# A change to a kernel

A Trainium2 kernel in raw Bass. Each change is traced through the code before it is run; then its result is given, and at the end why.

## The inputs

From the reference program:

~~~python
D_MODEL = 1024
BATCH = 1
SEQ = 256
DEPTH = 2
N_MIXERS = 2
HEAD_DIM = 64
N_HEADS = D_MODEL // HEAD_DIM
N_RWKV = (DEPTH + 1) // 2
N_MOBA = DEPTH // 2
DECAY_LORA = max(32, int(round(1.8 * D_MODEL ** 0.5 / 32)) * 32)
AAA_LORA = max(32, int(round(1.8 * D_MODEL ** 0.5 / 32)) * 32)
GATE_LORA = max(32, int(round(0.6 * D_MODEL ** 0.8 / 32)) * 32)
GN_EPS = HEAD_DIM * 1e-5
MOBA_BLOCK = 256
MOBA_TOPK = 3
Q_CHUNK = 128
ROPE_THETA = 10000.0
D_FF = -(-8 * D_MODEL // (3 * 256)) * 256
ALPHA = (2 * DEPTH) ** 0.25
BETA = (8 * DEPTH) ** -0.25
LN_EPS = 1e-5
DEPTH_2 = 1
N_MEM = 256
D_MIX = D_MODEL
ML_HEADS = 4
ML_DH = D_MIX // 2 // ML_HEADS
ML_W = ML_HEADS * ML_DH
ML_CHUNK = 64
CONV_W = 4
FX_HEADS = 8
FX_DH = (D_MIX - ML_W) // FX_HEADS
FX_W = FX_HEADS * FX_DH
Q_BLOCK = 128
X_HEADS = 4
X_DH = D_MODEL // X_HEADS
D_FF_2 = 4 * D_MODEL
EPS = 1e-6
IN_SIZES = (2 * ML_W, ML_W, ML_W, ML_HEADS, ML_HEADS, FX_W, FX_W, FX_W, FX_HEADS)
def setup_inputs(seed=0):
    out = dict(first_inputs(seed))
    for name, value in second_inputs(seed + 1).items():
        if name != "x":
            out[name + "_2"] = value
    return out
def setup_inputs(seed=0):
    import zlib
    import numpy as np
    out = dict(_drawn_inputs(seed))
    spreads = {}
    factors = {'rwkv_w1': 7.351,
     'rwkv_w2': 7.217,
     'rwkv_a0': 5.047,
     'rwkv_k_k': 7.266,
     'rwkv_k_a': 4.284,
     'rwkv_gn_g': 4.895,
     'rwkv_gn_b': 7.794,
     'ml_conv_b_2': 8.0,
     'ml_b_i_2': 64.0,
     'ml_b_f_2': 31.176,
     'fx_b_f_2': 26.648,
     'ln_x_2': 5.053,
     'ln_mem_2': 3.577}
    for name, (base, spread) in spreads.items():
        noise = np.random.default_rng([zlib.crc32(name.encode()), seed]).standard_normal(out[name].shape)
        drawn = base * np.exp(spread * noise) if base else spread * noise
        out[name] = __import__('jax').numpy.asarray(drawn.astype(out[name].dtype))
    for name, factor in factors.items():
        out[name] = (out[name] * factor).astype(out[name].dtype)
    return out
~~~

## The kernel

This version passes the check below. Parts that the changes do not touch are left out, as marked.

~~~python
from contextlib import ExitStack
import numpy as np
import concourse.bass as bass
from concourse import mybir
F32 = mybir.dt.float32
F32R = mybir.dt.float32r
ALU = mybir.AluOpType
ACT = mybir.ActivationFunctionType
AX_X = mybir.AxisListType.X
P = 128
T = 256
TT = T // P
C = 1024
KT = C // P
HD = 64
NEG = -1.0e30
# ... lines 17 to 24 left out
LORA = 64
# ... lines 26 to 29 left out
HB = 64
NL = 6
def constants():
# ... lines 33 to 51 left out
    low = np.where(j <= i, 0.0, NEG)
    c["causal"] = np.concatenate([low, np.zeros((P, P)), low], axis=1)
# ... lines 54 to 101 left out
for _name, _n in PARAMS:
    PCOL[_name] = sum(n for _, n in PARAMS[:len(PCOL)])
N_PARAMS = sum(n for _, n in PARAMS)
# ... lines 105 to 120 left out
LORA_B = GLORA - P
GB = 3 * LORA_B
RS = 44
def build(nc, d, out, upto=99):
    plan, first = weight_plan()
    n_slabs = len(plan)
    with ExitStack() as ctx:
        def sb(name, shape, dt=F32, where=None):
            return (where or ctx).enter_context(nc.sbuf_tensor(name, shape, dt))
        def sem(name):
            return ctx.enter_context(nc.semaphore(name))
        ps = ctx.enter_context(nc.psum_tensor("ps", [P, 8, 512], F32))
# ... lines 133 to 148 left out
        mx = sb("mx", [P, 8])
        sm = sb("sm", [P, 8])
        rs = sb("rs", [P, 8])
        ident = base_c[:, 0:P]
        causal = base_c[:, P:4 * P]
        with ExitStack() as a_rw:
            ar = sb("ar", [P, KT, TT, 2, P], where=a_rw)
            k_fm, r_fm = (ar[:, :, :, n, :].rearrange("p a t c -> p (a t) c") for n in range(2))
            rk_sel = sb("rk_sel", [P, KT, 2], where=a_rw)
            one_less_ka = sb("one_less_ka", [P, KT], where=a_rw)
            v_tm = sb("v_tm", [P, TT, C], where=a_rw)
            cols_r, n_r = const_columns("rwkv")
            rw_c = sb("rw_c", [P, n_r], where=a_rw)
            lora_wa = sb("lora_wa", [2 * LORA, T], where=a_rw)
            sw, av, kk = (sb(n, [P, 16, P], where=a_rw) for n in ("sw", "av", "kk"))
            sig_hi = sb("sig_hi", [P, T], F32R, a_rw)
            sig_b = sb("sig_b", [GB, T], F32R, a_rw)
            with ExitStack() as a:
                rx_hi = sb("rx_hi", [P, KT, T], F32R, a)
                rx_lo = sb("rx_lo", [P, KT, T], F32R, a)
                xt = sb("xt", [P, KT, T], where=a)
# ... lines 170 to 175 stand in the diff
            with ExitStack() as a:
                dd_m = [sb(f"dd_{n}", [P, TT, 2, 4, HB], where=a) for n in ("a", "b")]
                nt_m, w_m = (sb(n, [P, TT, 4, HB], where=a) for n in ("nt_m", "w_m"))
                off_m = [sb(f"off_{n}", [HB, TT, 4, HB], where=a) for n in ("a", "b")]
                rb = sb("rb", [P, 2, TT, 4, P], where=a)
                akrk_b = sb("akrk_b", [P, TT, 4, 2, P], where=a)
                g2_hi = sb("g2_hi", [P, 256], F32R, a)
                g2_lo = sb("g2_lo", [P, 256], F32R, a)
                gn_g = sb("gn_g", [P, 256], where=a)
                gn_b = sb("gn_b", [P, 256], where=a)
                cum, e_pos, e_neg, kmod = (sb(n, [P, 4, P], where=a) for n in ("cum", "e_pos", "e_neg", "kmod"))
                bk_tm = sb("bk_tm", [P, 2, 2, P], where=a)
                sig_lo = sb("sig_lo", [P, T], F32R, a)
# ... lines 189 to 195 stand in the diff
                bon = sb("bon", [P, 4, TT * 4], where=a)
                ymean, yvar, minus_half, yrs, last_mean, last_var, last_sd, last_rs = (sb(n, [P, TT * 4], where=a) for n in (
                    "ymean", "yvar", "minus_half", "yrs", "last_mean", "last_var", "last_sd", "last_rs"))
            g_sb, y_sq, y_fm, y_sb = (w_raw[:, 1, 512 * n:512 * n + 512].rearrange("p (a b) -> p a b", a=m)
                                for n, m in ((0, TT), (1, TT * 4), (2, 2), (3, TT * 4)))
            y_last = av[:, 0:4, :].rearrange("p a (b c) -> p (a b) c", c=HD)
            g2, g2b = (sw[:, n:n + 2, :].rearrange("p a b -> p (a b)") for n in (0, 2))
            sig_g, sig_g2 = sa_m[:, 0, :], sa_m[0:LORA_B, 1, :]
            y_last_sq = cum[:, :, :].rearrange("p a (b c) -> p (a b) c", c=HD)
            y_last_fm = kk[:, 0:4, :].rearrange("p (a b) c -> p a (b c)", a=2)
            g_last = kmod[:, :, :].rearrange("p (t a) c -> p t (a c)", t=TT)
            k_squared = rb[:, :, :, :, :].rearrange("p n t h c -> p (n t h) c")
            norm_k = akrk_b[:, :, :, :, :].rearrange("p t h s c -> p (t h s) c")
            akrk_m = (x_tm[:, :, :].rearrange("p t (h s c) -> p t h s c", h=4, s=2), akrk_b)
        def rc(name, lo=0, n=None):
            at, m = cols_r[name]
            return rw_c[:, at + lo:at + (n or m)]
        a_m = ctx.enter_context(ExitStack())
        x_hi = sb("x_hi", [P, KT, T], F32R, a_m)
        x_lo = sb("x_lo", [P, KT, T], F32R, a_m)
        xn = sb("xn", [P, TT, C], where=a_m)
        x_fm = sb("x_fm", [P, KT, T], where=a_m)
        gain = sb("gain", [P, 2, C], where=a_m)
# ... lines 219 to 225 stand in the diff
        gate_bi = sb("gate_bi", [36, 1], where=a_m)
        gate_hi, gate_lo = (mix_lo[:, n:n + 2, :].rearrange("p a b -> p (a b)")[:, 0:36 * KT].rearrange("p (k n) -> p k n", k=KT)
                            for n in (4, 6))
        gi_s, gst_s = mix_hi[:, 6, :], mix_hi[:, 7, :]
        with ExitStack() as a:
            hid = sb("hid", [P, 2, 512], where=a)
# ... lines 232 to 237 stand in the diff
            ma_vv = sb("ma_vv", [P, 2, TT, 256], where=a)
            ma_s = sb("ma_s", [P, 4, 3 * P], where=a)
            ma_p = sb("ma_p", [P, 4, 3 * P], where=a)
            ma_o = sb("ma_o", [P, 2, T], where=a)
            rope_c = sb("rope_c", [P, 2 * T], where=a)
        with ExitStack() as a:
            conv_out = sb("conv_out", [P, KT, T], where=a)
            ml_v = sb("ml_v", [P, TT, 512], where=a)
            ml_o = sb("ml_o", [P, TT, 512], where=a)
            fx_q = sb("fx_q", [P, 4, T], where=a)
            fx_k = sb("fx_k", [P, 4, T], where=a)
            fx_v = sb("fx_v", [P, TT, 512], where=a)
            se_s = sb("se_s", [P, 4, 3 * P], where=a)
            se_p = sb("se_p", [P, 4, 3 * P], where=a)
            bias = sb("bias", [P, 4, 3 * P], where=a)
            zf, za, ones_t, gi = (sb(n, [12, T], where=a) for n in ("zf", "za", "ones_t", "gi"))
            gst = sb("gst", [HD, T], where=a)
            tc = sb("tc", [P, TT, HD], where=a)
            em = sb("em", [P, 8], where=a)
            den = sb("den", [P, 8], where=a)
            ml_rs = sb("ml_rs", [P, 8], where=a)
            se_o = sb("se_o", [P, 2, T], where=a)
            factor_col, factor_dev = (sb(n, [P, TT], where=a) for n in ("factor_col", "factor_dev"))
            factor_wide = se_s[:, 0, 0:T].rearrange("p (t c) -> p t c", t=TT)
            factor_row = se_s[:, 1, 0:T]
            mem_tm = conv_out[:, :, :].rearrange("p (t a) c -> p t (a c)", t=TT)
            ml_z = fx_q[0:36, 0, :]
            ml_y = x_fm[:, 0:4, :].rearrange("p a (b c) -> p (a b) c", c=P)
            ml_sq = x_fm[:, 4:8, :].rearrange("p a (b c) -> p (a b) c", c=P)
        with ExitStack() as a:
            xq_fm = sb("xq_fm", [P, KT, T], where=a)
            cr_s = sb("cr_s", [P, 4, 512], where=a)
            cr_p = sb("cr_p", [P, 4, 512], where=a)
            cr_o = sb("cr_o", [P, 2, T], where=a)
            zero_m = sb("zero_m", [P, T], where=a)
        raw_loaded = [sem(f"raw_loaded{i}") for i in range(RAW)]
        hi_done, lo_done, slab_done = sem("hi_done"), sem("lo_done"), sem("slab_done")
        dve_step, act_step, pool_step = sem("dve_step"), sem("act_step"), sem("pool_step")
        consts_loaded, par_loaded, x_loaded, xt_loaded = (
# ... lines 277 to 283 stand in the diff
        def halves_first(w, m):
            return w.rearrange("p (k h m f) -> p k h m f", h=4, m=2, f=HD // 2)[:, :, :, m]
        def halves_placed(w, m):
            return w.rearrange("p (k m h f) -> p k m h f", m=2, h=4, f=HD // 2)[:, :, m]
        def wview(w, i, kind):
            v = w[:, i % WS, :]
            return v.rearrange("p (k n) -> p k n", k=8 if kind == "wide" else 2)
        pe_step = sem("pe_step")
        HEADS = [0, 2, 1, 3]
        mixed_ready, scaled_ready, mu_ready = sem("mixed_ready"), sem("scaled_ready"), sem("mu_ready")
        first_raw, first_hi, first_lo = sem("first_raw"), sem("first_hi"), sem("first_lo")
        gate1_loaded = sem("gate1_loaded")
        gate_hi_done, gate_lo_done, sig_hi_done, sig_lo_done = (
            sem(n) for n in ("gate_hi_done", "gate_lo_done", "sig_hi_done", "sig_lo_done"))
        mix_hi_done, mix_lo_done = sem("mix_hi_done"), sem("mix_lo_done")
        lora1_mm, lora1_out = sem("lora1_mm"), sem("lora1_out")
        proj_taken = sem("proj_taken")
        chain_ready, chain_taken = sem("chain_ready"), sem("chain_taken")
        side_ready, side_act, side_dve = sem("side_ready"), sem("side_act"), sem("side_dve")
        kk2_ready, rkr_ready, cum_ready, exp_done, prep_ready, growth_done, k_scale_ready = (
            sem(n) for n in ("kk2_ready", "rkr_ready", "cum_ready", "exp_done", "prep_ready", "growth_done", "k_scale_ready",))
        inv_ready = [sem(f"inv_ready{t}") for t in range(TT)]
# ... lines 306 to 310 left out
        rate_ready, rate_taken, norm_ready, norm_taken = (
            sem(n) for n in ("rate_ready", "rate_taken", "norm_ready", "norm_taken"))
# ... lines 313 to 320 left out
        RATE_BANKS = [(6, 7), (2, 3), (4, 0), (2, 3)]
# ... lines 322 to 353 left out
        def wait_side(eng, n):
            by_dve = side_order[n][1] in BY_DVE
            count = sum((k in BY_DVE) == by_dve for _, k in side_order[:n + 1])
# ... lines 357 to 432 left out
        def _(sp):
# ... lines 434 to 443 left out
            for n, k in enumerate((slice(0, KT // 2), slice(KT // 2, KT))):
                sp.dma_start(xt[:, k, :], d["xT"][:, k]).then_inc(xt_loaded[n], 16)
# ... lines 446 to 472 left out
            for n, (t, at) in enumerate(((0, slice(0, C)), (1, slice(0, 512)), (1, slice(512, C)))):
# ... lines 474 to 477 left out
        def _(act):
# ... lines 479 to 506 left out
            def scale(q, ks=slice(0, KT)):
# ... lines 508 to 512 left out
                for k in range(ks.start, ks.stop):
                    at = KT * MIXES[q][1] + k
                    nc.scalar.activation(mixed[:, q % 2, k, :], xt[:, k, :], ACT.Copy,
# ... lines 516 to 519 left out
            for n in range(2):
                act.wait_ge(xt_loaded[n], 16)
# ... lines 522 to 538 left out
            for n, w in enumerate(("w2", "a2")):
# ... lines 540 to 544 left out
            nc.scalar.activation(lora_wa[0:LORA, :], ps[0:LORA, 4, 0:T], ACT.Tanh)
            nc.scalar.copy(lora_wa[LORA:2 * LORA, :], ps[LORA:2 * LORA, 4, 0:T]).then_inc(lora1_out, 1)
# ... lines 547 to 567 left out
            def key_scale(g):
                act.wait_ge(rate_taken, 2 * g + 2)
# ... lines 570 to 572 left out
                for m in range(2):
                    ins = nc.scalar.activation(kmod[:, 2 * m:2 * m + 2, :], av[:, 4 * g + 2 * m:4 * g + 2 * m + 2, :], ACT.Identity,
# ... lines 575 to 577 left out
            def growth(g):
# ... lines 579 to 582 left out
                nc.scalar.activation(mid_plus[:, :], cum[:, :, P // 2 - 1], ACT.Copy, scale=DECAY)
                link(nc.scalar.activation(mid_minus[:, :], cum[:, :, P // 2 - 1], ACT.Copy, scale=-DECAY))
# ... lines 585 to 587 left out
            def decay(g):
# ... lines 589 to 593 left out
                for m in range(2):
                    nc.scalar.activation(sdec[:, g, m:m + 1], cum[:, 2 * m, P - 1:P], ACT.Exp, scale=-DECAY,
# ... lines 596 to 612 left out
            def take_rates(g):
                for q, (name, dst) in enumerate((("rwkv_w0", sw), ("rwkv_a0", av))):
# ... lines 615 to 619 left out
                    ins.then_inc(rate_taken, 1)
# ... lines 621 to 633 left out
                    ins = nc.scalar.copy((g_sb if g < 3 else g_last)[:, :, :], z.rearrange("p (a b) -> p a b", a=2))
                else:
                    f = slice(0, T) if g < 3 else tok(int(k == S_YU))
                    z = z.rearrange("p (a b) -> p a b", a=2)[:, :, f]
                    if g:
                        act.wait_ge(rwkv_lo_done, g)
                    nc.scalar.copy((y_fm if g < 3 else y_last_fm)[:, :, f], z)
                    ins = nc.scalar.copy(mix_hi[:, 2 * g:2 * g + 2, f], z)
                ins.then_inc(side_act, 1)
            def chain_step(g, k):
                z = chain_bank(g, k)
                low, high = slice(0, HB), slice(HB, P)
                if k in (C_U0, C_U1):
                    ins = nc.scalar.copy(u_m[low, :], z[low, 0:256])
                elif k in (C_V0, C_V1):
                    ins = nc.scalar.copy(u_m[high, :], z[high, 0:256])
                elif k in (C_SA0, C_SA1):
                    if (g, k) == (0, C_SA0):
                        act.wait_ge(sig_lo_done, 1)
                    ins = nc.scalar.copy(sa_m[low, k == C_SA1, :], z[low, 0:256])
                elif k in (C_SB0, C_SB1):
# ... lines 655 to 662 stand in the diff
                ins.then_inc(chain_taken, 1)
            def take_near(g):
                n = side_at(g, S_NT)
                act.wait_ge(side_ready, n + 1)
                nc.scalar.copy(nt_m[:, :, :, :].rearrange("p t h c -> p (t h c)"), ps[:, side_bank(n), :]).then_inc(side_act, 1)
            def take_turned(g, slot, t):
                act.wait_ge(inv_taken[t], SLOTS * g + slot + 1)
                nc.scalar.copy(by_bank(dd_m[g % 2][:, t, 1]), level_banks(t, 1)).then_inc(turned_taken[t], 1)
            def last_deviation(t):
                act.wait_ge(yvar_ready, 4 + t)
                at = slice(4 * t, 4 * t + 4)
                nc.scalar.activation(last_sd[:, at], last_var[:, at], ACT.Sqrt, bias=eps_c[:, 1:2], scale=1.0 / HD)\
                 .then_inc(ysd_ready, 1)
            def gate_high(g):
                if g:
                    act.wait_ge(side_ready, side_at(g - 1, S_G) + 1)
                act.wait_ge(gate_lora_loaded, 64 * (g + 1))
                nc.scalar.copy(g2_hi[:, :], g2)
                nc.scalar.copy(g2b_s[:, :], g2b[0:GB]).then_inc(gate_hi_done, 1)
            squares(0)
            for g in range(3):
# ... lines 684 to 775 left out
            def normalized(q, t, src):
# ... lines 777 to 781 left out
                else:
                    ins = nc.scalar.activation(xn[:, t, at], src[:, t, at], ACT.Copy, scale=rstd[:, t:t + 1])
                ins.then_inc(xn_act if t else xn0_ready, 1)
            def to_features(q, k):
                name, g_at, b_at, e, mean = NORMS[q]
                act.wait_ge(tr_ready, KT * FM_NORMS.index(q) + 2 * (k // 2) + 2)
                if q not in BY_PARTS and q != 5:
                    return nc.scalar.activation(x_hi[:, k, :], feature_tile(q, k), ACT.Copy, scale=pcol(g_at[0], g_at[1] + k))
                if q == 4:
                    return nc.scalar.activation(x_fm[:, k, :], feature_tile(q, k), ACT.Identity,
                                                scale=ln1_gain[:, k:k + 1], bias=ln1_offset[:, k:k + 1])
# ... lines 793 to 795 left out
                return nc.scalar.activation(x_fm[:, k, :], feature_tile(q, k), ACT.Copy, scale=pcol(g_at[0], g_at[1] + k))
# ... lines 797 to 845 left out
            def load_gain(which, layer, q):
# ... lines 847 to 851 left out
                for n, s in enumerate(("g", "b")):
                    nc.scalar.dma_start(gain[:, n, :], d[f"{which}_{s}"][layer:layer + 1, :].partition_broadcast(P))\
# ... lines 854 to 886 left out
            def take(n, i, dst, scale=1.0):
                act.wait_ge(slab_done, i + 1)
                nc.scalar.activation(dst, ps[:, n % 3, :].rearrange("p (a b) -> p a b", a=2), ACT.Copy,
# ... lines 890 to 959 left out
            def take_scaled(name, j, dst, func=ACT.Copy):
# ... lines 961 to 981 left out
            nc.scalar.activation(gst_s[0:12], gst[0:12, :], ACT.Copy, scale=-1.0)
# ... lines 983 to 1077 left out
        def _(pool):
            plink = chain(pool, pool_step)
            def operands(g):
# ... lines 1081 to 1084 left out
                plink(tt(av[:, k4, :], kk[:, k4, :], av[:, k4, :], ALU.mult))
                pool.wait_ge(growth_done, g + 1)
                tt(av[:, k4, :], av[:, k4, :], e_neg[:, :, :], ALU.mult)
                tt(sw[:, k4, :], kmod[:, :, :], e_neg[:, :, :], ALU.mult)
                pool.wait_ge(a_ready, g + 1)
                plink(tt(kk[:, k4, :], r_fm[:, k4, :], kmod[:, :, :], ALU.mult))
                tt(r_fm[:, k4, :], r_fm[:, k4, :], e_pos[:, :, :], ALU.mult).then_inc(prep_ready, 1)
            def outputs(g):
                at = slice(256 * g, 256 * g + 256)
                tt = nc.gpsimd.tensor_tensor
                pool.wait_ge(ymean_ready, g + 1)
                plink(tt(y_sb[:, :, :], y_sb[:, :, :], along(ymean[:, :], HD), ALU.subtract))
                tt(y_sq[:, :, :], y_sb[:, :, :], y_sb[:, :, :], ALU.mult).then_inc(ysq_ready, 1)
                pool.wait_ge(yvar_ready, g + 1)
                plink(nc.gpsimd.tensor_scalar(yrs[:, :], yvar[:, :], 1.0 / HD, GN_EPS, ALU.mult, ALU.add))
                plink(tt(yrs[:, :], yrs[:, :], minus_half[:, :], ALU.pow))
                v8 = v_tm[:, :, at].rearrange("p t (h c) -> p t h c", c=HD)
                for t in range(TT):
                    tt(y_sq[:, 4 * t:4 * t + 4, :], v8[:, t], along(bon[:, g, 4 * t:4 * t + 4], HD), ALU.mult)
                plink(tt(y_sb[:, :, :], y_sb[:, :, :], along(yrs[:, :], HD), ALU.mult))
                flat = lambda y: y[:, :, :].rearrange("p (t h) c -> p t (h c)", t=TT)
                pool.wait_ge(gn_loaded, 32 * (g + 1))
                plink(tt(flat(y_sb), flat(y_sb), over(gn_g[:, :], TT), ALU.mult))
                plink(tt(flat(y_sb), flat(y_sb), over(gn_b[:, :], TT), ALU.add))
                plink(tt(flat(y_sb), flat(y_sb), flat(y_sq), ALU.add))
                wait_side(pool, side_at(g, S_G))
# ... lines 1111 to 1116 stand in the diff
                if g:
                    outputs(g - 1)
            pool.wait_ge(prep_ready, 4)
            wait_side(pool, side_at(3, S_BON))
            tt = nc.gpsimd.tensor_tensor
            offset, factor = (e[:, :, :].rearrange("p (t a) c -> p t (a c)", t=TT) for e in (e_pos, e_neg))
            for t in range(TT):
                ins = tt(offset[:, t].rearrange("p (h c) -> p h c", c=HD),
                         v_tm[:, t, 768:1024].rearrange("p (h c) -> p h c", c=HD), along(bon[:, 3, 4 * t:4 * t + 4], HD), ALU.mult)
            plink(ins)
            pool.wait_ge(gn_loaded, 128)
            plink(tt(offset, offset, over(gn_b[:, :], TT), ALU.add))
            wait_side(pool, side_at(3, S_G))
            tt(factor, g_last[:, :, :], over(gn_g[:, :], TT), ALU.mult)
            tt(offset, offset, g_last[:, :, :], ALU.mult).then_inc(bonus_ready, 1)
            def gain_offset(q, t, n):
                at = slice(512 * n, 512 * n + 512)
                plink(nc.gpsimd.tensor_tensor(x_tm[:, t, at], xn[:, t, at], gain[:, 0, at], ALU.mult))
                ins = nc.gpsimd.tensor_tensor(x_tm[:, t, at], x_tm[:, t, at], gain[:, 1, at], ALU.add)
                if n:
                    ins.then_inc(xtm_ready, 1)
            for q in range(3):
                pool.wait_ge(xlo_ready, KT * FM_NORMS.index(q) + KT)
                pool.wait_ge(gain_loaded, 32 * (q + 1))
                for t in range(TT):
                    for n in range(2):
                        if q == 1:
                            pool.wait_ge(o_ready, t + 1)
                        else:
                            pool.wait_ge(hid_ready, (0, 0, 11)[q] + 2 * t + n + 1)
                        gain_offset(q, t, n)
            pool.wait_ge(factor_set, 1)
            for name, n in (("ml_qk", 4), ("fx_qk", 4)):
                for j in range(n):
                    pool.wait_ge(p_taken, P_FIRST[name] + j + 1)
                    if name == "ml_qk":
                        part = conv_in[:, 2 * j:2 * j + 2, 3:T + 3]
                    else:
                        part = (fx_q, fx_k)[j // 2][:, 2 * (j % 2):2 * (j % 2) + 2, :]
                    nc.gpsimd.tensor_tensor(part, part, over(factor_row, 2), ALU.mult).then_inc(factored, 1)
        @block.vector
        def _(dve):
            link = chain(dve, dve_step)
            V = nc.vector
# ... lines 1161 to 1166 stand in the diff
                dve.wait_ge(hi_done, i + 1 + r * per)
                if i in HALVES:
                    for m in range(2):
                        ins = V.tensor_tensor(halves_placed(w_lo[:, i % WS, :], m), halves_first(w_raw[:, i % RAW, :], m),
                                              halves_placed(w_hi[:, i % WS, :], m).bitcast(F32), ALU.subtract)
                    ins.then_inc(lo_done, 1)
                    return
                V.tensor_tensor(w_lo[:, i % WS, :], w_raw[:, i % RAW, :], w_hi[:, i % WS, :].bitcast(F32),
                                ALU.subtract).then_inc(lo_done, 1)
            def mix(q, ks=slice(0, KT)):
                for k in range(ks.start, ks.stop):
                    dve.wait_ge(scaled_ready, KT * q + k + 1)
                    ins = V.scalar_tensor_tensor(mixed[:, q % 2, k, 1:T], xt[:, k, 0:T - 1],
                                                 pcol("rwkv_mu", KT * MIXES[q][1] + k), mixed[:, q % 2, k, 1:T],
                                                 ALU.mult, ALU.add)
                ins.then_inc(mixed_ready, 1)
            def mix_low(n, q, dst, high, k=slice(0, KT)):
                dve.wait_ge(mix_hi_done, n + 1 + (k.stop == KT))
                V.tensor_tensor(dst[:, k, :], mixed[:, q % 2, k, :], high[:, k, :].bitcast(F32),
                                ALU.subtract).then_inc(mix_lo_done, 1)
            dve.wait_ge(par_loaded, 16)
# ... lines 1188 to 1190 left out
            for n, k in enumerate(halves):
# ... lines 1192 to 1220 left out
            def decays(g):
                k4 = slice(4 * g, 4 * g + 4)
                dve.wait_ge(rate_taken, 2 * g + 1)
# ... lines 1224 to 1311 left out
            def gate_low(g):
                dve.wait_ge(gate_hi_done, g + 1)
                V.tensor_tensor(g2_lo[:, :], g2, g2_hi[:, :].bitcast(F32), ALU.subtract)
                low = g2b_s[2 * LORA_B:GB, :]
                V.tensor_tensor(low, g2b[2 * LORA_B:GB], low.bitcast(F32), ALU.subtract).then_inc(gate_lo_done, 1)
# ... lines 1317 to 1411 left out
            def to_features(q, k):
                name, g_at, b_at, e, mean = NORMS[q]
                dve.wait_ge(tr_ready, KT * FM_NORMS.index(q) + 2 * (k // 2) + 2)
                if q == 4:
                    return V.tensor_scalar(x_fm[:, k, :], feature_tile(q, k), ln1_gain[:, k:k + 1], ln1_offset[:, k:k + 1],
# ... lines 1417 to 1608 left out
            for dst, name in ((ln1_gain, "ln_ffn_g"), (ln1_offset, "ln_ffn_b")):
# ... lines 1610 to 1810 left out
        def _(pe):
# ... lines 1812 to 1824 left out
            def wide_as_ready(i, hi_x, lo_x, bank, order, x_ready, late=None, half=None):
# ... lines 1826 to 1830 left out
                for n, (k, count) in enumerate(order):
# ... lines 1832 to 1846 left out
                        f = slice(P * t, P * t + P)
                        last = three(ps[:, bank, T * t:T * t + T], hi_x[:, k, f], lo_x[:, k, f], wh[:, k, :], wl[:, k, :],
                                     k == 0, k == KT - 1)
                last.then_inc(slab_done, 1)
            def tall_unit(i, hi_x, lo_x, start, stop, t, n, base=0):
                wh, wl = wview(w_hi, i, "tall"), wview(w_lo, i, "tall")
                for k in range(2):
                    f, c = slice(P * t, P * t + P), slice(512 * n, 512 * n + 512)
                    last = three(ps[:, base + 2 * t + n, :], hi_x[:, k, f], lo_x[:, k, f], wh[:, k, c], wl[:, k, c],
                                 start and k == 0, stop and k == 1)
                if t and n:
                    last.then_inc(slab_done, 1)
                elif stop:
                    last.then_inc(bank_done, 1)
            def tall(i, hi_x, lo_x, start, r=0, per=0):
                wait_slab(pe, i, r, per)
                for t in range(TT):
                    for n in range(2):
                        tall_unit(i, hi_x, lo_x, start, False, t, n)
            mm = nc.tensor.matmul
            fence = chain(pe, pe_step)
# ... lines 1868 to 1873 stand in the diff
                else:
                    wide_as_ready(i, mix_hi, mix_lo, 0, [(k, k // 4 + 1) for k in range(KT)], mix_lo_done,
                                  half=first_lo)
            pe.wait_ge(mixed_ready, 5)
            pe.wait_ge(lora1_loaded, 32)
            for k in range(KT):
                for n, w in enumerate((w1, a1)):
                    last = mm(ps[LORA * n:LORA * n + LORA, 4, 0:T], w[:, k, :], mixed[:, n, k, :], start=k == 0, stop=k == KT - 1)
            last.then_inc(lora1_mm, 1)
            def chain_bank(g, k):
                n = chain_at(g, k)
                if n >= 2:
                    pe.wait_ge(chain_taken, n - 1)
                return ps[:, n % 2, :]
            def free_side(n):
                if n >= 2:
                    wait_side(pe, n - 2)
                return ps[:, side_bank(n), :]
            def head(h):
                return slice(HD * (h % 2), HD * (h % 2) + HD), h // 2
            def halves_of(h):
                return slice(HB * h, HB * h + HB)
            def side_step(g, k):
                n = side_at(g, k)
                z = free_side(n)
                b_t, k_t = av[:, 4 * g:4 * g + 4, :], sw[:, 4 * g:4 * g + 4, :]
                if k == S_BON:
                    pe.wait_ge(prep_ready, g + 1)
                    for t in range(TT):
                        for m in range(2):
                            last = mm(z[:, 4 * t + 2 * m:4 * t + 2 * m + 2], kk[:, 4 * g + 2 * m + t, :], rk_sel[:, 2 * g + m, :],
# ... lines 1905 to 1910 left out
                elif k == S_G:
                    pe.wait_ge(sig_lo_done, 1)
                    pe.wait_ge(gate_lo_done, g + 1)
                    for t in range(TT):
                        three(z[:, T * t:T * t + T], sig_hi[:, tok(t)], sig_lo[:, tok(t)], g2_hi[:, :], g2_lo[:, :], True, False)
                        last = mm(z[:, T * t:T * t + T], sig_b[:, tok(t)], g2b_s[:, :], start=False, stop=True)
                elif k in PAIRS:
                    t, src = int(k in (S_BA1, S_KA1)), b_t if k in (S_BA0, S_BA1) else k_t
                    both = (z, free_side(n + 1))
                    c0 = HB if k in (S_BA0, S_BA1) else 0
                    for m in range(2):
                        for q in range(2):
                            f = slice(HD * q, HD * q + HD)
                            last = mm(both[q][:, T * m + c0:T * m + T], src[f, 2 * m + t, :],
                                      ar[f, 2 * g + m, t, :, :].rearrange("p s c -> p (s c)")[:, c0:T], start=True, stop=True)
# ... lines 1926 to 1934 left out
            def decay_and_rate(g):
                both = [ps[:, n, :] for n in RATE_BANKS[g]]
                for m in range(2):
                    for q, z in enumerate(both):
                        f = slice(LORA * q, LORA * q + LORA)
                        last = mm(z[:, T * m:T * m + T], wa2[f, 256 * g + P * m:256 * g + P * m + P], lora_wa[f, :],
# ... lines 1941 to 1943 left out
            def key_norm(g):
                pe.wait_ge(kk2_ready, g + 1)
                mm(ps[:, NORM_BANK[g], :], rc("headones"), k_squared[:, 4 * g:4 * g + 4, :].rearrange("p a b -> p (a b)"),
                   start=True, stop=True).then_inc(norm_ready, 1)
            def near_scores(g):
                pe.wait_ge(a_ready, g + 1)
                pe.wait_ge(prep_ready, g + 1)
                n = side_at(g, S_AB)
                ab, nt = free_side(n), free_side(n + 1)
                b_t = av[:, 4 * g:4 * g + 4, :]
                for phase in range(2):
                    for t in range(TT):
                        for m in range(2):
                            for hf in range(2):
                                for z, q in ((ab, phase), (nt, 1 - phase)):
                                    f, s = slice(HD * q, HD * q + HD), 2 * q + m
                                    at = slice(256 * t + HB * s, 256 * t + HB * s + HB)
                                    b_h, a_h = b_t[f, 2 * m + t, halves_of(hf)], ar[f, 2 * g + m, t, 0, halves_of(hf)]
                                    if z is ab:
                                        ab_last = mm(z[halves_of(hf), at], b_h, a_h, start=True, stop=True)
                                    else:
                                        nt_last = mm(z[halves_of(hf), at], a_h, b_h, start=True, stop=True)
                    if phase == 0:
# ... lines 1967 to 1979 stand in the diff
                dd, rb_g, akrk_g, off_g = dd_m[g % 2], rb[:, g % 2], akrk_m[g % 2], off_m[g % 2]
                v = lambda t, h: v_tm[:, t, 256 * g + HD * h:256 * g + HD * h + HD]
# ... lines 1982 to 1995 stand in the diff
                    pe.wait_ge(inv_taken[t], SLOTS * (g + 1))
                    for s, h in enumerate(HEADS):
                        last = mm(z[half, HD * h:HD * h + HD], dd[half, t, 0, s, :], u_m[half, HD * h:HD * h + HD],
                                  start=True, stop=True)
                elif k in (C_V0, C_V1):
                    pe.wait_ge(chain_taken, chain_at(g, k))
                    for s, h in enumerate(HEADS):
                        last = mm(z[HB:P, HD * h:HD * h + HD], off_g[:, t, s, :], sa_m[0:HB, t, HD * h:HD * h + HD],
                                  start=False, stop=s == 3)
                elif k == C_ST:
                    pe.wait_ge(chain_taken, chain_at(g, k))
                    for h in range(4):
                        q, m = head(h)
                        o = z[q, HD * m:HD * m + HD]
                        mm(o, bk_tm[:, 0, m, q], sa_m[:, 0, HD * h:HD * h + HD], start=True, stop=False)
# ... lines 2011 to 2022 stand in the diff
                            at = slice(HD * h, HD * h + HD)
                            last = mm(z[f, at], rb_g[:, t, s, f], sa_m[:, t, at], start=False, stop=s == 3)
                last.then_inc(chain_ready, 1)
            pe.wait_ge(mix_lo_done, 3)
            for i in range(4, 8):
                pe.wait_ge(proj_taken, i - 3)
                if i == 6:
                    pe.wait_ge(rate_taken, 8)
                wide_fm(i, rx_hi, rx_lo, i % 4)
                if i == 4:
                    pe.wait_ge(lora1_out, 1)
                    pe.wait_ge(lora2_loaded, 32)
                    pe.wait_ge(consts_loaded, 32)
                    decay_and_rate(0)
                    pe.wait_ge(proj_taken, 4)
                    decay_and_rate(1)
                    pe.wait_ge(proj_taken, 5)
                    decay_and_rate(2)
                    pe.wait_ge(mixed_ready, 7)
                    pe.wait_ge(gate1_loaded, 16)
                    for lo_c, hi_c, at in ((0, P, 0), (P, GLORA, T)):
                        for k in range(KT):
                            last = mm(ps[0:hi_c - lo_c, 5, at:at + T], g1[:, k, lo_c:hi_c], mixed[:, 1, k, :],
                                      start=k == 0, stop=k == KT - 1)
                    last.then_inc(lora1_mm, 1)
                    pe.wait_ge(rate_taken, 2)
                    key_norm(0)
                    pe.wait_ge(rate_taken, 4)
# ... lines 2051 to 2074 left out
            def value_parts(slot, t):
                n0 = 2 * sum(V_PARTS[:slot]) + t * V_PARTS[slot]
                for part in range(n0, n0 + V_PARTS[slot]):
                    v_part(part)
            for g in range(4):
                for slot in range(SLOTS):
                    n, dd = slot // 2 + 1, dd_m[g % 2]
                    links = chain_steps(g, slot)
                    for t in range(TT):
# ... lines 2084 to 2095 left out
                        if slot % 2 == 0:
                            for h, f, here, there in blocks:
                                mm(level(h, there, 0), nt_m[here, t, h], dd[here, t, 0, h], start=True, stop=True)
                            for h, f, here, there in blocks:
                                last = mm(level(h, there, 1), dd[here, t, 0, h], ident[here, here], start=True, stop=True)
                        else:
                            for h, f, here, there in blocks:
                                last = mm(level(h, here, 0), dd[there, t, 1, h], w_m[there, t, h], start=True, stop=True)
# ... lines 2104 to 2189 left out
            def ffn(name, q):
                s0, n, h0, per, rounds = FFN[name]
                slabs = per * (2 if name == "ff2" else 3)
                def step(j, r=0):
                    up, down = ffn_slabs(name, j)
                    if j < n:
                        if h0 + j >= 2:
                            pe.wait_ge(ffn_taken, h0 + j - 1 + r * per)
                        for m, i in enumerate(up):
# ... lines 2199 to 2225 left out
            def p_transposes(u, s, kind):
                pe.wait_ge(p_ready, u + 1)
                for n, (c0, tq, tk) in enumerate(BLOCKS[kind]):
# ... lines 2229 to 2239 left out
            def moba_scores(g):
# ... lines 2241 to 2243 left out
                for t, c0, c1 in CAUSAL:
                    for m in range(2):
                        for h in range(4):
                            f = slice(HD // 2 * h, HD // 2 * h + HD // 2)
                            last = mm(ps[:, 4 + h, c0:c1], ma_q2[f, m, tok(t)], ma_k2[f, m, 0:c1 - c0], start=m == 0, stop=m == 1)
# ... lines 2249 to 2253 left out
            def moba_outputs(g):
# ... lines 2255 to 2257 left out
                for m in range(2):
                    pe.wait_ge(pt_taken, 4 * g + 2 * m + 2)
                    for t in range(TT):
                        for h in (2 * m, 2 * m + 1):
                            last = mm(ps[head(h)[0], bank, T * m + P * t:T * m + T], ma_vv[:, g % 2, t, HD * h:HD * h + HD],
# ... lines 2263 to 2328 left out
            def row(n):
# ... lines 2330 to 2335 left out
                mm(ps[:, 3, 0:T], gsel[:, n, :], gi_s if n < 4 else gst_s, start=True, stop=True).then_inc(row_ready, 1)
# ... lines 2337 to 2352 left out
            def fx_scores(g):
# ... lines 2354 to 2356 left out
                for m in range(2):
                    for t, c0, c1 in CAUSAL:
                        for h in (2 * m, 2 * m + 1):
                            q = head(h)[0]
                            last = mm(ps[:, 4 + h, c0:c1], fx_q[q, 2 * g + m, tok(t)], fx_k[q, 2 * g + m, 0:c1 - c0],
# ... lines 2362 to 2367 left out
            def fx_outputs(g):
                for m in range(2):
                    pe.wait_ge(pt_taken, U_FX + 4 * g + 2 * m + 2)
                    for t in range(TT):
                        for h in (2 * m, 2 * m + 1):
                            at = slice(256 * g + HD * h, 256 * g + HD * h + HD)
                            last = mm(ps[head(h)[0], 4, T * m + P * t:T * m + T], fx_v[:, t, at], se_p[:, h, T * t:T + P * t],
# ... lines 2375 to 2386 left out
            for u in range(4):
                for t, c0, c1 in CAUSAL:
                    last = mm(ps[:, 4 + u, c0:c1], conv_out[:, u, tok(t)], conv_out[:, 4 + u, 0:c1 - c0], start=True, stop=True)
# ... lines 2390 to 2398 left out
            for t in range(TT):
                for u in range(4):
# ... lines 2401 to 2403 left out
                    last = mm(o, se_p[:, u, P * t:P * t + P], v(0), start=True, stop=not t)
                    if t:
                        last = mm(o, se_p[:, u, T:T + P], v(1), start=False, stop=True)
# ... lines 2407 to 2447 left out
            def cross_scores(u):
                pe.wait_ge(p_taken, P_FIRST["x_q"] + u + 1)
                for t in range(TT):
                    for k in range(2):
                        last = mm(ps[:, 4 + u, T * t:T * t + T], xq_fm[:, 2 * u + k, tok(t)], xk_fm[:, 2 * u + k, 0:T],
                                  start=k == 0, stop=k == 1)
                last.then_inc(scores_ready, 1)
            def cross_outputs(u):
                pe.wait_ge(pt_taken, U_X + u + 1)
                for m in range(2):
                    for tk in range(TT):
                        last = mm(ps[:, 4 + u, T * m:T * m + T], gain[:, tk, T * u + P * m:T * u + P * m + P],
# ... lines 2460 to 2494 left out
def lay_out(inputs):
    a = {k: np.ascontiguousarray(v) for k, v in inputs.items()}
    plan, _ = weight_plan()
    slabs = np.empty((len(plan), P, SLAB), np.float32)
    for i, (kind, src, layer, r0, c0) in enumerate(plan):
# ... lines 2500 to 2511 left out
    out = {
# ... lines 2513 to 2516 left out
        "params": np.ascontiguousarray(np.concatenate([cols[n] for n, _ in PARAMS], axis=1)),
# ... lines 2518 to 2540 left out
~~~

## The check

Each version is built for the chip and then run in the instruction-level simulator with its race detector on. The run must end, and the outputs must be finite and agree with the reference within bounds. A version can fail by a data race, a semaphore race, a deadlock, NaN or inf, wrong values, a read of memory that it has not written, or a refusal by the build. The simulator fills memory that was never written with NaN and refuses most reads of bytes that still belong to an earlier tile.

## Change 1, to the kernel above

~~~diff
--- before.py
+++ after.py
@@ -170,6 +170,7 @@
                 less_mu = sb("less_mu", [P, KT * T], where=a)
                 mixed = sb("mixed", [P, 2, KT, T], where=a)
             wa2 = v_tm[:, 1, :]
+            state = lora_wa[:, :].rearrange("p (m q c) -> p m q c", m=2, q=2)
             w1 = v_tm[:, 0, 0:KT * LORA].rearrange("p (k n) -> p k n", k=KT)
             a1 = v_tm[:, 0, KT * LORA:2 * KT * LORA].rearrange("p (k n) -> p k n", k=KT)
             g1 = x_tm[:, :, :].rearrange("p t c -> p (t c)")[:, 0:KT * GLORA].rearrange("p (k n) -> p k n", k=KT)
@@ -189,7 +190,6 @@
                 g2b_s = sb("g2b_s", [GB, 256], F32R, a)
                 u_m = sb("u_m", [P, 256], where=a)
                 sa_m = sb("sa_m", [P, TT, 256], where=a)
-                state = sb("state", [P, 2, HD], where=a)
                 mid_plus, mid_minus, first_decay = (sb(n, [P, 4], where=a) for n in ("mid_plus", "mid_minus", "first_decay"))
                 mid_step = sb("mid_step", [P, 2], where=a)
                 sdec = sb("sdec", [P, 4, 2], where=a)
@@ -219,7 +219,6 @@
         xk_fm = sb("xk_fm", [P, KT, T + 3], where=a_m)
         conv_in = xk_fm
         gsel = sb("gsel", [P, 12, P], F32R, a_m)
-        ln1_gain, ln1_offset = (sb(n, [P, KT], where=a_m) for n in ("ln1_gain", "ln1_offset"))
         sel = sb("sel", [P, 12], where=a_m)
         gate_w = sb("gate_w", [P, KT, 16], where=a_m)
         gate_bf = sb("gate_bf", [12, 1], where=a_m)
@@ -232,6 +231,7 @@
             act_f = sb("act_f", [P, 2, 512], where=a)
             hid_hi = sb("hid_hi", [P, 2, 512], F32R, a)
             hid_lo = sb("hid_lo", [P, 2, 512], F32R, a)
+            ln1_gain, ln1_offset = (sb(n, [P, KT], where=a) for n in ("ln1_gain", "ln1_offset"))
         with ExitStack() as a:
             ma_q, ma_k, ma_q2, ma_k2, rt_q, rt_k = (sb(n, [P, 2, T], where=a) for n in
                                                   ("ma_q", "ma_k", "ma_q2", "ma_k2", "rt_q", "rt_k"))
@@ -277,7 +277,7 @@
             sem("consts_loaded"), sem("par_loaded"), sem("x_loaded"), [sem("xt_loaded0"), sem("xt_loaded1")])
         lora1_loaded, lora2_loaded = sem("lora1_loaded"), sem("lora2_loaded")
         out_stored = sem("out_stored")
-        eps_set = sem("eps_set")
+        eps_set, blank_set = sem("eps_set"), sem("blank_set")
         def wait_slab(eng, i, r=0, per=0):
             eng.wait_ge(lo_done, i + 1 + r * per)
         HALVES = [first["qkv"] + 3 * g + n for g in range(4) for n in range(2)]
@@ -655,8 +655,9 @@
                     ins = nc.scalar.copy(sa_m[high, k == C_SB1, :], z[high, 0:256])
                 elif k == C_ST:
                     for m in range(2):
-                        ins = nc.scalar.activation(state[:, m, :], z[:, HD * m:HD * m + HD], ACT.Copy,
-                                                   scale=sdec[:, g, m:m + 1])
+                        for q, rows_q in enumerate((low, high)):
+                            ins = nc.scalar.activation(state[rows_q, m, q, :], z[rows_q, HD * m:HD * m + HD], ACT.Copy,
+                                                       scale=sdec[rows_q, g, m:m + 1])
                 else:
                     t = int(k == C_Y1)
                     ins = nc.scalar.copy((y_sb if g < 3 else y_last)[:, 4 * t:4 * t + 4, :], z[:, 0:256].rearrange("p (h c) -> p h c", h=4))
@@ -1111,6 +1112,9 @@
                 tt(flat(y_sb), flat(y_sb), g_sb[:, :, :], ALU.mult).then_inc(y_ready, 1)
             operands(0)
             plink(nc.gpsimd.memset(minus_half[:, :], -0.5))
+            pool.wait_ge(rate_taken, 8)
+            nc.gpsimd.memset(state[0:HD, :, 1, :], 0.0)
+            plink(nc.gpsimd.memset(state[HD:P, :, 0, :], 0.0))
             for g in range(4):
                 if g < 3:
                     operands(g + 1)
@@ -1161,6 +1165,7 @@
             for n, e in enumerate((LN_EPS, GN_EPS, RMS_EPS)):
                 ins = V.memset(eps_c[:, n:n + 1], e)
             link(ins)
+            V.memset(av[:, 0, :], 0.0).then_inc(blank_set, 1)
             def lo(i, r=0, per=0):
                 if i >= n_slabs:
                     return
@@ -1868,6 +1873,10 @@
             def warm(z, n):
                 for _ in range(n):
                     mm(z[:, 0:P], ident, ident, start=True, stop=True)
+            pe.wait_ge(blank_set, 1)
+            pe.wait_ge(xt_loaded[0], 16)
+            for _ in range(12):
+                mm(ps[:, 7, 0:P], av[:, 0, :], av[:, 0, :], start=True, stop=True)
             for i in range(4):
                 if i:
                     wide_fm(i, mix_hi, mix_lo, i % 4)
@@ -1967,13 +1976,12 @@
                         fence(nt_last)
                 ab_last.then_inc(side_ready, 1)
                 nt_last.then_inc(side_ready, 1)
-            def from_state(g, part, z):
-                for s, h in enumerate(HEADS):
-                    q, m = head(h)
-                    if s == 2:
-                        fence(last)
+            def from_state(g, part, z, last_of_half):
+                for m in range(2):
                     for f in (halves_of(0), halves_of(1)):
-                        last = mm(z[f, HD * h:HD * h + HD], ar[q, 2 * g + m, 1, part, f], state[q, m, :], start=s == 0, stop=False)
+                        last = mm(z[f, P * m:P * m + P], ar[:, 2 * g + m, 1, part, f],
+                                  state[:, m, :, :].rearrange("p q c -> p (q c)"), start=False,
+                                  stop=last_of_half and m == 1 and f.start == 0)
                 return last
             def chain_step(g, k):
                 z = chain_bank(g, k)
@@ -1982,14 +1990,13 @@
                 t = int(k in (C_U1, C_SA1, C_V1, C_SB1))
                 both = (halves_of(0), halves_of(1))
                 if k in (C_U0, C_U1):
+                    for s, h in enumerate(HEADS):
+                        for f in both:
+                            last = mm(z[f, HD * h:HD * h + HD], akrk_g[:, t, s, 0, f], v(t, h), start=s == 0,
+                                      stop=not t and f.start == 0 and s == 3)
                     if t:
                         pe.wait_ge(chain_taken, chain_at(g, C_ST) + 1)
-                        last = from_state(g, 0, z)
-                        fence(last)
-                    for s, h in enumerate(HEADS):
-                        for f in both:
-                            last = mm(z[f, HD * h:HD * h + HD], akrk_g[:, t, s, 0, f], v(t, h), start=not t and s == 0,
-                                      stop=f.start == 0 and s == 3)
+                        last = from_state(g, 0, z, True)
                 elif k in (C_SA0, C_SA1, C_SB0, C_SB1):
                     half = halves_of(int(k in (C_SB0, C_SB1)))
                     pe.wait_ge(chain_taken, chain_at(g, k))
@@ -2011,12 +2018,11 @@
                         last = mm(o, bk_tm[:, 1, m, q], v(0, h), start=False, stop=True)
                 else:
                     t = int(k == C_Y1)
-                    if t:
-                        last = from_state(g, 1, z)
-                        fence(last)
                     for s, h in enumerate(HEADS):
                         for f in both:
-                            last = mm(z[f, HD * h:HD * h + HD], akrk_g[:, t, s, 1, f], v(t, h), start=not t and s == 0, stop=False)
+                            last = mm(z[f, HD * h:HD * h + HD], akrk_g[:, t, s, 1, f], v(t, h), start=s == 0, stop=False)
+                    if t:
+                        last = from_state(g, 1, z, False)
                     pe.wait_ge(chain_taken, chain_at(g, (C_SB0, C_SB1)[t]) + 1)
                     for s, h in enumerate(HEADS):
                         for f in both:
~~~

### Trace

1. Hunks, in order.
   - `state` becomes a view of `lora_wa` `[128, 256]`, shaped `(m q c)` = 2·2·64.
   - The own buffer `state [P, 2, HD]` (512 bytes) goes. The buffers after it in the inner RWKV scope move down.
   - `ln1_gain, ln1_offset` (32 bytes each) leave `a_m` and follow `hid_lo` in the first phase scope.
   - `blank_set` is added.
   - ScalarE's C_ST copy becomes four copies, each 64 partitions by 64 columns.
   - GpSimd waits for `rate_taken` 8 and clears the two off-diagonal blocks.
   - VectorE clears `av[:, 0, :]`.
   - TensorE waits on `blank_set` and `xt_loaded[0]`, then runs 12 products into bank 7.
   - `from_state` becomes K=128, N=128. In U and Y the `akrk` products now come first and the fences go.

2. Do the new state indices match the old ones? Head h uses partitions 64·(h%2) and m = h//2. The output columns are 64h = 128m + 64q. C_ST leaves head h in `z[q, HD * m:HD * m + HD]`. ScalarE puts the low rows in `state[low, m, 0]` and the high rows in `state[high, m, 1]`, with `sdec` from the same rows. `from_state` writes `z[f, P * m:P * m + P]`, so column 64q+c of m holds the sum over p of `ar[p, 2g+m, 1, part, f]` times `state[p, m, q, c]`. With the off-diagonal zero, only head 2m+q contributes. For h=1, m=0 and q=1 give rows 64..127 and columns 64..127. For h=2, m=1 and q=0 give rows 0..63 and columns 128..191. For h=3 the columns are 192..255. The values match.

3. Could the unused half be NaN, since 0·NaN is NaN? The four blocks tile all 256 columns on all 128 partitions. ScalarE writes two per m and GpSimd two. `ar` holds both heads' features in its rows, and the old code read both halves. All terms are finite, provided the clears come before the reads.

4. Are the GpSimd clears after the last read of `lora_wa`? The readers are the `decay_and_rate(g)` products. `take_rates` makes two increments per g, so 8 means ScalarE has drained all four. Each drain follows its products' completion. `pool.wait_ge(rate_taken, 8)` therefore comes after TensorE's last read, and after ScalarE's own writes of `lora_wa`. ScalarE's later state writes touch other blocks, so they do not collide with the clears.

5. Can that wait hang? It sits after `operands(0)` and before `operands(1)`. TensorE waits for the same value at `if i == 6: pe.wait_ge(rate_taken, 8)`, so rates 3 come before slab 6. The hang would need ScalarE or TensorE to wait for `prep_ready` 2 ahead of rates 3. `prep_ready` 1 is already given by `operands(0)`. The order of ScalarE's first loop is left out. In the printed part of that path TensorE waits only for `proj_taken`, `rate_taken` and inputs. No cycle shows.

6. What orders the clears before TensorE's first `from_state(0, ...)`? No semaphore is dedicated to it. GpSimd issues both clears, links the second, then runs `operands(1)`, whose last instruction raises `prep_ready` to 2. `near_scores(1)` waits for exactly that with `pe.wait_ge(prep_ready, g + 1)`. When does the chain of group 0 reach C_U1? C_SA0 waits `inv_taken[t]` at `SLOTS * (g + 1)`, so it needs every inversion slot of group 0. V0, SB0 and ST come after it. The double buffers `dd_m[g % 2]`, `off_m[g % 2]` and `akrk_m[g % 2]` show that the chain of g overlaps the inversion of g+1, whose slot 0 needs `near_scores(1)`. `chain_steps` is left out, so the exact slot is inferred. The clears on eight cores are covered because the link waits on completion, and cores run their shares in order. This is the thinnest ordering in the change.

7. Overwriting of state: C_ST of g+1 is copied only after its `chain_ready`. That product follows Y1 of g on TensorE, and products complete in order, as the Trainium skill's TensorE page says. The WAR case is closed by that.

8. Accumulation bits in U1. Now `start=s == 0` on both halves, HEADS order 0, 2, 1, 3. The first product for each half clears the bank's bits on its two quadrants. Heads 2, 1 and 3 find clear bits and overwrite. `from_state` with `start=False` then adds on columns 0..127 and 128..255, all with set bits. Quadrants 0-1 and 2-3 stay independent. The low half gets its stop at m=1, f=0. The high half stays open for V1, as in U0. Y1 is alike, with `rb_g` closing it. Y0 and U0 keep their flags.

9. Were the dropped fences needed? They separated row tiles: K=64 at rows 0..63, K=64 at 64..127, and K=128. The PSUM page warns of two row tiles in one bank. Now every product of U and of Y has K=128, one row tile, so queue order is enough. V with rows 0..63 still comes after `pe.wait_ge(chain_taken, chain_at(g, k))`, which follows U's own copy.

10. U1's `akrk` and `v(1, h)` reads now come before the wait for C_ST's copy. `chain_bank` still waits for the tile two steps back, so the bank is free. `akrk_g[:, 1]` comes from side steps. Before this, TensorE has waited for the finished inversion of t=0 and, by step 6, for side banks of the next group. The writers of `v_tm` lie in left-out lines. Value parts run in inversion slots, ahead of the chain. No printed line shows a reader left exposed.

11. The warm products. `V.memset(av[:, 0, :], 0.0).then_inc(blank_set, 1)` precedes `pe.wait_ge(blank_set, 1)`. `av` is in `a_rw`, not in the inner overlaid scopes. The next writer is ScalarE in `take_rates(0)`, after TensorE's later rate products, so the reads are over. Bank 7 is next used by `RATE_BANKS[0]`, written by TensorE with its own start. `xt_loaded[0]` gets one DMA of 16 from the sync queue, with nothing of TensorE before it in print. Both operands are FP32 in SBUF, which is legal.

12. `ln1_*` now lies 16384 bytes into the phase scope, after four 4096-byte tiles. In the MoBA scope, six 2048-byte tiles plus `ma_vv` 4096 also make 16384, so it shares bytes with `ma_s`. In the mixer scope 8192+4096+4096 makes 16384, so it shares with `fx_q`, and `ml_z` with it. Is it live across either? The reader is q == 4, which makes `x_fm` features. The `factored` products and `gain_offset` over q 0..2 place q == 4 after the second FFN. `fx_q` is filled from projections of these features, so after every read. The write is VectorE's late loop, whose neighbours are left out. It would fail if it ran before `ma_s` was finished. In program order it stands well past the norm helpers.

13. Later `a_m` buffers slide by 64 bytes, and RWKV tail buffers by 512. Early loads into `gate_w` or `rope_c` wait at left-out lines; no printed line shows a new overlap. Space shrinks.

14. Weighing: the arithmetic, bits, row tiles and warm reads all close. The riskiest new access is TensorE's first read of the zero blocks, closed by `pe.wait_ge(prep_ready, g + 1)` in `near_scores(1)`, with the moved `ln1_*` lifetime next. The forecast is a pass, with a race as the likeliest alternative.

Verdict before the run: it passes the check (chance of passing: 77 in 100).

### Result

The version passed the check. It also gave the right result on a Trainium2 chip.

## Why change 1 passed

A near version read memory that it had not written, or went out of bounds:

~~~text
RuntimeError: Attempt to read data for sbuf tensor ln1_offset (id: 128) accessed memory that's potentially conflicting with
  - hid (line 129, 
~~~

From that version to this one:

~~~diff
--- before.py
+++ after.py
@@ -232,4 +232,5 @@
             hid_hi = sb("hid_hi", [P, 2, 512], F32R, a)
             hid_lo = sb("hid_lo", [P, 2, 512], F32R, a)
+            ln1_gain, ln1_offset = (sb(n, [P, KT], where=a) for n in ("ln1_gain", "ln1_offset"))
         with ExitStack() as a:
             ma_q, ma_k, ma_q2, ma_k2, rt_q, rt_k = (sb(n, [P, 2, T], where=a) for n in
@@ -270,5 +271,4 @@
             cr_o = sb("cr_o", [P, 2, T], where=a)
             zero_m = sb("zero_m", [P, T], where=a)
-        ln1_gain, ln1_offset = (sb(n, [P, KT]) for n in ("ln1_gain", "ln1_offset"))
         raw_loaded = [sem(f"raw_loaded{i}") for i in range(RAW)]
         hi_done, lo_done, slab_done = sem("hi_done"), sem("lo_done"), sem("slab_done")
@@ -278,5 +278,5 @@
         lora1_loaded, lora2_loaded = sem("lora1_loaded"), sem("lora2_loaded")
         out_stored = sem("out_stored")
-        eps_set = sem("eps_set")
+        eps_set, blank_set = sem("eps_set"), sem("blank_set")
         def wait_slab(eng, i, r=0, per=0):
             eng.wait_ge(lo_done, i + 1 + r * per)
@@ -1166,4 +1166,5 @@
                 ins = V.memset(eps_c[:, n:n + 1], e)
             link(ins)
+            V.memset(av[:, 0, :], 0.0).then_inc(blank_set, 1)
             def lo(i, r=0, per=0):
                 if i >= n_slabs:
@@ -1873,4 +1874,8 @@
                 for _ in range(n):
                     mm(z[:, 0:P], ident, ident, start=True, stop=True)
+            pe.wait_ge(blank_set, 1)
+            pe.wait_ge(xt_loaded[0], 16)
+            for _ in range(12):
+                mm(ps[:, 7, 0:P], av[:, 0, :], av[:, 0, :], start=True, stop=True)
             for i in range(4):
                 if i:
~~~

The likeliest break is the moved `ln1_gain, ln1_offset`. Tiles allocated in sibling `with ExitStack() as a:` scopes reuse the same bytes. The line after `hid_lo`, `ln1_gain, ln1_offset = (sb(n, [P, KT], where=a) ...)`, puts the pair behind four tiles of 4096 bytes, so at byte 16384 of that scope, clear of `hid`, `act_f`, `hid_hi` and `hid_lo`.

The near version allocated them after the phase scopes had closed, with no `where`, so they started at the bytes where those scopes start. Those are the bytes of `hid`. Its message names exactly this pair: a read of `ln1_offset` against `hid`. `hid` is feed-forward scratch; likely it is used between the write and the read of the gains, but those lines are left out.

At byte 16384 the other scopes hold `ma_s`, `fx_q` and `cr_p`. The pass shows that no checked read met a conflict there; the order of these uses is not fully printed. The rule, that overlapping tiles must not both be live, comes from the message and the code.

The zero half of `state` holds through `pool.wait_ge(rate_taken, 8)` before the clears, and likely through the `prep_ready` wait in `near_scores(1)` before the first read. The pair's difference does not test that.

The trace in hindsight. Step 12 decided it only partly: it computed byte 16384 rightly, behind `hid_lo`, and weighed `ma_s` and `fx_q`, but never said that clearing `hid` was the point, and it left out the cross scope, where `xq_fm` 8192 plus `cr_s` 8192 puts `cr_p` at 16384.

Step 6 is false in "The clears on eight cores": each clear covers 64 partitions, so four cores, counted from the operand's start; both use the same four, and the second's completion still covers the first.

Step 5 is false in saying that TensorE's printed path waits "only for `proj_taken`, `rate_taken` and inputs": it also waits for `lora1_out`, and `key_norm(0)` waits for `kk2_ready`.

Steps 5, 6, 10, 12 and 13 rested on left-out order, step 6 on an inferred `chain_steps`. The pass settles for the simulated run that there is no deadlock and no reported conflict there; the chip run gave the right result.

To carry over. When a small tile moves between nested allocation scopes, compute its byte offset in every sibling scope and check that no tile on those bytes is used between its write and its last read, the scratch of the phase that uses it first of all.
